# A change to a kernel

A Trainium2 kernel in Tile for eight cores. Each change is traced through the code before it is run; then its result is given, and at the end why.

## The inputs

From the reference program:

~~~python
D_MODEL = 1024
BATCH = 1
SEQ = 256
DEPTH = 2
EPS = 1e-6
Q_BLOCK = 128
RET_HEADS = 4
RET_DK = 128
RET_DV = 256
RET_CHUNK = 128
DIFF_HEADS = 8
DIFF_DH = 64
MLA_HEADS = 16
MLA_Q_LORA = 256
MLA_KV_LORA = 128
MLA_NOPE = 64
MLA_ROPE = 32
MLA_V = 64
ROPE_THETA = 10000.0
REL_BUCKETS = 32
REL_MAX_DIST = 128
D_FF = 4 * D_MODEL
N_BRANCH = 3
RET_QK_W = RET_HEADS * RET_DK
RET_V_W = RET_HEADS * RET_DV
DIFF_QK_W = 2 * DIFF_HEADS * DIFF_DH
DIFF_V_W = DIFF_HEADS * 2 * DIFF_DH
MLA_QH = MLA_NOPE + MLA_ROPE
MLA_KVH = MLA_NOPE + MLA_V
MLA_V_W = MLA_HEADS * MLA_V
IN_SPLITS = (RET_QK_W, RET_QK_W, RET_V_W, RET_V_W,
             DIFF_QK_W, DIFF_QK_W, DIFF_V_W,
             MLA_Q_LORA, MLA_KV_LORA, MLA_ROPE,
             N_BRANCH * D_MODEL)
D_IN = sum(IN_SPLITS)
kernel_name = 'hybrid_gated_retention_diffattn_mla_block'
_drawn_inputs = setup_float32
def setup_float32(seed: int = 0) -> dict:
    key = jax.random.key(0)
    ks = jax.random.split(key, 32)
    f32 = jnp.float32
    def w(k, shape, fan_in):
        return jax.random.normal(k, shape, f32) * fan_in ** -0.5
    def gain(k, shape):
        return 1.0 + 0.05 * jax.random.normal(k, shape, f32)
    L = DEPTH
    return {
        'x': jax.random.normal(ks[0], (BATCH, SEQ, D_MODEL), f32),
        'rel_bias': 0.5 * jax.random.normal(ks[1], (REL_BUCKETS, DIFF_HEADS), f32),
        'pre_mix_g': gain(ks[2], (L, D_MODEL)),
        'w_in': w(ks[3], (L, D_MODEL, D_IN), D_MODEL),
        'w_ret_o': w(ks[4], (L, RET_V_W, D_MODEL), RET_V_W),
        'lambda_q1': 0.1 * jax.random.normal(ks[5], (L, DIFF_DH), f32),
        'lambda_k1': 0.1 * jax.random.normal(ks[6], (L, DIFF_DH), f32),
        'lambda_q2': 0.1 * jax.random.normal(ks[7], (L, DIFF_DH), f32),
        'lambda_k2': 0.1 * jax.random.normal(ks[8], (L, DIFF_DH), f32),
        'diff_subln_g': gain(ks[9], (L, 2 * DIFF_DH)),
        'w_diff_o': w(ks[10], (L, DIFF_V_W, D_MODEL), DIFF_V_W),
        'mla_q_norm_g': gain(ks[11], (L, MLA_Q_LORA)),
        'w_mla_uq': w(ks[12], (L, MLA_Q_LORA, MLA_HEADS * MLA_QH), MLA_Q_LORA),
        'mla_kv_norm_g': gain(ks[13], (L, MLA_KV_LORA)),
        'w_mla_ukv': w(ks[14], (L, MLA_KV_LORA, MLA_HEADS * MLA_KVH), MLA_KV_LORA),
        'w_mla_o': w(ks[15], (L, MLA_V_W, D_MODEL), MLA_V_W),
        'w_out': w(ks[16], (L, D_MODEL, D_MODEL), D_MODEL),
        'post_mix_g': gain(ks[17], (L, D_MODEL)),
        'pre_mlp_g': gain(ks[18], (L, D_MODEL)),
        'w_up': w(ks[19], (L, D_MODEL, D_FF), D_MODEL),
        'w_down': w(ks[20], (L, D_FF, D_MODEL), D_FF),
        'post_mlp_g': gain(ks[21], (L, D_MODEL)),
    }
def setup_float32(seed=0):
    import zlib
    import numpy as np
    out = dict(_drawn_inputs(seed))
    spreads = {}
    factors = {'mla_q_norm_g': 5.84, 'mla_kv_norm_g': 3.135}
    for name, (base, spread) in spreads.items():
        noise = np.random.default_rng([zlib.crc32(name.encode()), seed]).standard_normal(out[name].shape)
        drawn = base * np.exp(spread * noise) if base else spread * noise
        out[name] = __import__('jax').numpy.asarray(drawn.astype(out[name].dtype))
    for name, factor in factors.items():
        out[name] = (out[name] * factor).astype(out[name].dtype)
    return out
def setup_inputs():
    return {k: jnp.asarray(v).astype(jnp.bfloat16) for k, v in setup_float32(0).items()}
~~~

## The kernel

This version passes the check below. Parts that the changes do not touch are left out, as marked.

~~~python
import math
import ml_dtypes
import numpy as np
import concourse.bass as bass
from concourse import mybir
BF = mybir.dt.bfloat16
F32 = mybir.dt.float32
F16 = mybir.dt.float16
FR = mybir.dt.float32r
AF = mybir.ActivationFunctionType
OP = mybir.AluOpType
GROUPS = [list(range(8))]
EPS = 1e-6
NEG = -1e30
C8 = ("core_a", "core_b", "hbm")
OFF_RQ, OFF_RK, OFF_RV, OFF_RG = 0, 512, 1024, 2048
OFF_DQ, OFF_DK, OFF_DV = 3072, 4096, 5120
OFF_LAT, OFF_GATE = 6144, 6560
def input_shard_spec():
    return {
        "w_ret_o": (None, None, C8),
        "w_diff_o": (None, None, C8),
        "w_mla_o": (None, None, C8),
        "w_out": (None, C8, None),
        "w_up": (None, None, C8),
        "w_down": (None, C8, None),
        "w_mla_uq": (None, None, C8),
        "w_mla_ukv": (None, None, C8),
    }
def _consts():
# ... lines 31 to 74 left out
    for r in range(8):
        cols = np.concatenate([np.arange(16 * r, 16 * r + 16), 128 + np.arange(16 * r, 16 * r + 16)])
        kt[r, :, 0:32] = np.tile(mt[0:32], (2, 1))[:, cols]
        kt[r, :, 32:64] = np.tile(mt[32:64], (2, 1))[:, cols]
    return bf.astype(ml_dtypes.bfloat16), fc.astype(np.float16), mt.astype(f), dt.astype(np.float16), kt
LOG = []
class Sched:
    HOP = {"same": 0.12, "cross": 0.22}
    def __init__(self, banks):
        self.free = {}
        self.chains = []
        self.ev = {}
        self.banks = [[0.0, i] for i in range(banks)]
        self.dma = 0.0
        self.filler = None
    def add(self, prio, gen, t0=0.0):
        self.chains.append(dict(prio=prio, gen=gen, ready=t0, pend=t0, eng=None, cur=None, waiting=None))
# ... lines 92 to 109 left out
    def shared(self, kw, eng):
        return max((t + 0.15 for b in kw.get("rd", kw.get("free", ())) for e, t in b.acc.items() if e != eng), default=0.0)
# ... lines 112 to 160 left out
            eng, dur, fn = c["pick"]
            kw = c["cur"][4]
            if eng == "PE" and self.filler is not None:
                self.filler(self.free.get(eng, 0.0), st)
            self.free[eng] = st + dur
            LOG.append((round(st,2), round(st+dur,2), eng, c["prio"], getattr(c["gen"],"__name__","?"), round(c["ready"],2)))
            for b in kw.get("alloc", ()):
                self.banks.sort()
                b.i = self.banks.pop(0)[1]
            fn()
            end = st + dur
            for b in kw.get("rd", kw.get("free", ())):
                b.acc[eng] = end
            for b in kw.get("free", ()):
                self.banks.append([end, b.i])
            if kw.get("side"):
                c["pend"] = max(c["pend"], end)
            else:
                c["ready"] = end
                c["pend"] = max(c["pend"], end)
                c["eng"] = eng
            if "post" in kw:
                kw["post"](end)
            if not self.advance(c):
                live.remove(c)
        return max(self.free.values())
PRIO = {
    "pre": [4.58, 3.61, 5.2, 0.63],
    "lat": [0.06, 2.18, -0.28, -0.07],
    "vals": [4.31, -0.21, 1.65, 5.05],
    "diff_in": [5.06, 2.25, -0.36, -0.6],
    "diff": [-0.62, 4.81, -0.19, 0.85],
    "mla": [4.33, 3.56, 0.4, 0.93],
    "ret": [0.4, 4.82, 1.56, 3.4],
    "gates": [4.08, 5.17, 3.29, 3.44],
    "wo": [4.21, 2.5, 4.44, 3.05],
    "outp": [0.23, 1.46, 4.99, 0.22],
    "post_mix": [0.38, 0.69, 4.56, 4.58],
    "mlp": [-0.21, 0.4, 4.61, -0.81],
    "down": [0.13, 2.0, 5.25, 4.71],
}
ORDER = [["lat", "s1", "dq", "ml", "dk", "s5", "s2", "rv", "s6", "rt", "s3", "dv", "rqk", "rg", "gg", "out", "o", "s4", "up", "down"],
         ["lat", "dq", "rg", "ml", "gg", "rqk", "dk", "dv", "o", "rv", "out", "up", "down"]]
class Bk:
    i = None
    def __init__(self):
        self.acc = {}
def kernel(tc, ins, outs):
    nc = tc.nc
    out = outs[0]
    pid = nc.sync.partition_id()
    pidv = nc.vector.partition_id()
    pida = nc.scalar.partition_id()
    nc.scalar.preload_act_table_set("natural_log_exp_and_others")
    bf_np, fc_np, mt_np, dt_np, kt_np = _consts()
    d_bf = nc.inline_tensor(bf_np, name="k_bf")
    d_fc = nc.inline_tensor(fc_np, name="k_fc")
    d_mt = nc.inline_tensor(mt_np, name="k_mt")
    d_dt = nc.inline_tensor(dt_np, name="k_dt")
    d_kt = nc.inline_tensor(kt_np, name="k_kt")
    scratch = nc.dram_tensor("bias_scratch", [128, 384], BF)
    from contextlib import ExitStack
    es = ExitStack()
    es_c = ExitStack()
    with es:
        es.enter_context(es_c)
        cp = es.enter_context(tc.sbuf_pool(name="cp", bufs=1))
        ps = es.enter_context(tc.psum_pool(name="ps", bufs=1))
        cache = {}
        def T(name, shape, dtype=F32):
            if name not in cache:
                cache[name] = cp.tile(list(shape), dtype, name=name)
            return cache[name]
        NB = 7
        BANK = [ps.tile([128, 512], F32, name=f"bank{i}") for i in range(8)]
        SC = Sched(NB)
        def pv(b, shape=(128, 512), dtype=F32):
            a = BANK[b.i][:]
            if dtype != F32:
                a = a.bitcast(dtype)
            n = 1
            for s in shape[1:]:
                n *= s
            a = a[0:shape[0], 0:n]
            if len(shape) == 3:
                a = a.rearrange("p (a b) -> p a b", b=shape[2])
            elif len(shape) == 4:
                a = a.rearrange("p (a b c) -> p a b c", b=shape[2], c=shape[3])
            return a
        def PE(n, cols, fn, **kw):
            return ("op", "PE", n * max(0.026, cols * 0.000514), fn, kw)
        def AC(cols, fn, extra=0.0, **kw):
            return ("op", "ACT", 0.1 + cols / 1200 + extra, fn, kw)
        def DV(cols, fn, rate=1, **kw):
            return ("op", "DVE", 0.07 + cols / (960 * rate), fn, kw)
        def CP(o, i, cols, scale=None, **kw):
            if scale is None:
                alt = lambda: nc.vector.tensor_copy(o(), i())
            else:
                alt = lambda: nc.vector.tensor_scalar(out=o(), in0=i(), scalar1=scale, scalar2=None, op0=OP.mult)
            kw["alt"] = [("DVE", 0.07 + cols / 960, alt)]
            return ("op", "ACT", 0.1 + cols / 1200, lambda: act(o(), i(), AF.Copy, **({} if scale is None else dict(scale=scale))), kw)
        def PO(dur, fn, **kw):
            return ("op", "POOL", dur, fn, kw)
        def act(o, i, f, **kw):
            return nc.scalar.activation(out=o, in_=i, func=f, **kw)
        tt = nc.vector.tensor_tensor
        ts = nc.vector.tensor_scalar
        stt = nc.vector.scalar_tensor_tensor
        mm = nc.tensor.matmul
        cpv = nc.vector.tensor_copy
        RV = [{}, {}]
        FIN = [None, None]
        sem_of, box = {}, {}
        def open_block(l):
            es_c.close()
            new = []
            def buf(ll, key, shape, dtype, shared=True):
                nm = "_".join(str(k) for k in key)
                RV[ll][key] = T(f"rv_{nm}" + ("" if shared else f"_{ll}"), shape, dtype)
                new.append((ll, key))
            for t in range(2):
                if l == 1:
                    buf(0, ("e4", t), [128, 1024], BF, False)
                buf(l, ("h", t), [128, 8, 128], BF)
                buf(l, ("lat", t), [128, 8, 64], FR)
                for b in range(3):
                    buf(l, ("e1", b, t), [128, 8, 128], BF)
# ... lines 289 to 293 left out
        def open_final():
            es_c.close()
            for t in range(2):
                FIN[t] = T(f"rv_e1_0_{t}", [128, 8, 128], BF)
            start_block([("fin", t) for t in range(2)], "sf")
        def start_block(new, stream):
            aps = [dst(k) for k in new]
            box["cc"] = es_c.enter_context(tc.collective(replica_groups=GROUPS, shared_outs=aps, sems=len(new), stream=stream))
            for k, r in zip(new, box["cc"].sems):
                sem_of[k] = r
        def dst(key):
            return FIN[key[1]][:].rearrange("p a b -> p (a b)") if key[0] == "fin" else RV[key[0]][key[1]][:]
        def SEND(key, src, pat="R p f -> S p R f", kind="repeat"):
            def fn():
                cc, d, r = box["cc"], dst(key), sem_of[key]
                inc = cc.remote_dma_broadcast_einops(d, src(), remote_sem=r, **{kind: pat}, **(dict(sizes={"m": 16}) if "(m j)" in pat else {}))
                cc.wait_inc(r, inc, acquire=[d])
            def post(end):
                st = slot(end + 0.45, 0.73)
                SC.ev["rv", key] = (st + 0.73 + 0.25, "x")
            return PO(0.15, fn, side=True, post=post)
        queued = []
        def slot(at, us):
            st = max([at] + [q[0] + q[1] for q in queued[-8:] if q[3] <= at] + [b + u for b, u in sent[-4:]])
            sent.append((st, us))
            for q in queued[-8:]:
                if q[3] > at:
                    q[0] += us
                    if q[2] in SC.ev:
                        SC.ev[q[2]] = (SC.ev[q[2]][0] + us, "x")
            SC.dma = max(SC.dma, st) + us
            return st
        sent = []
        loads, ends, every = [], [], []
        def ld(o, i, us, depth=3):
            def fn():
                with nc.allow_non_contiguous_dma(reason="one column of a small table"):
                    d = nc.sync.dma_start(out=o(), in_=i())
                if depth > 7:
                    return
                if len(loads) >= depth:
                    tc.add_manual_dep(d.ins, loads[-depth].ins.name,
                                      mybir.DependencyInfo(mybir.DependencyClass.Sync, mybir.DependencyReason.DATA),
                                      reason="few loads in flight")
                loads.append(d)
            return us, fn
        def LD(ev, o, i, us, depth=3):
            us, fn = ld(o, i, us, depth)
            def post(end):
                st = max(end + 0.65, SC.dma)
                SC.dma = st + us
                queued.append([st, us, ev, end + 0.65])
                every.append(st + us + 0.9)
                if depth < 8:
                    ends.append(st + us + 0.9)
                SC.ev[ev] = (st + us + 1.0, "x")
                SC.free["SP"] = max(end, ends[-depth] if depth < 8 and len(ends) >= depth else 0.0, every[-8] if len(every) > 7 else 0.0)
            return ("op", "SP", 0.46 if us < 1.2 else 0.72, fn, dict(side=True, post=post))
        W = [{}, {}]
        def loader(l):
            w = W[l]
            A = ins["w_in"][l].rearrange("(kt p) n -> p kt n", p=128)
            depth = 3 if l else 4
            def halves(key, o, i, us):
                n = o().shape[1] // 2
                for k in range(2):
                    yield LD((key, l) if k else (key, l, "half"), lambda: o()[:, k * n:k * n + n], lambda: i()[:, k * n:k * n + n],
                             us / 2, depth)
            def cols(key, o, off, n=128, mul=None):
                yield from halves(key, o, lambda: A[:, :, bass.ds((pid * 128 if mul is None else mul) + off, n)], 1.456)
            def after(key):
                return ("wait", ("done", key, 0)) if l else ("join",)
            w["lat"] = T("wlat", [128, 8, 416], BF)
            w["dqk"] = T("wdqk", [128, 2, 8, 128], BF)
            w["v"] = T("wv", [128, 8, 384], BF)
            w["rqk"] = T("wrqk", [128, 2, 8, 128], BF)
            w["g"] = T("wg", [128, 4, 8, 128], BF)
            seg = {}
            def segment(f):
                seg[f.__name__] = f
            @segment
            def lat():
                yield after("lat")
                for i in range(2):
                    yield LD(("lat", i, l), lambda: w["lat"][:, i * 4:i * 4 + 4], lambda: A[:, i * 4:i * 4 + 4, OFF_LAT:OFF_GATE], 1.29)
            @segment
            def dq():
                yield after("dqk")
                yield from cols("dq", lambda: w["dqk"][:, 0], OFF_DQ)
            @segment
            def dk():
                yield after("dqk")
                yield from cols("dk", lambda: w["dqk"][:, 1], OFF_DK)
            @segment
            def s1():
                if l == 0:
                    yield from small
            @segment
            def s2():
                if l == 0:
                    yield ("wait", "brow")
                    yield LD("scratch", lambda: scratch[:, :], lambda: brow[:, 0:384], 0.28, 8)
            @segment
            def s3():
                if l == 0:
                    sv = scratch[:, :].flatten()[127:127 + 128 * 383].rearrange("(q l) -> q l", l=383)[:, 0:256]
                    yield ("wait", "scratch")
                    yield LD("bias", lambda: B[:], lambda: sv, 0.18, 8)
            @segment
            def s4():
                if l == 0:
                    yield from small2[:3]
            @segment
            def s5():
                if l == 0:
                    yield from small2[3:]
            @segment
            def s6():
                if l == 0:
                    yield LD("mt", lambda: mt[64:128, :], lambda: d_mt[:, :], 0.2, 8)
            @segment
            def dv():
                yield after("v")
                yield from cols("dv", lambda: w["v"][:, :, 0:128], OFF_DV)
            @segment
            def rv():
                yield after("v")
                yield from cols("rv", lambda: w["v"][:, :, 128:384], OFF_RV, 256, (pid // 2) * 256)
            @segment
            def ml():
                w["uq"] = T(f"wuq{l}", [128, 2, 192], BF)
                yield LD(("uq", l), lambda: w["uq"][:], lambda: ins["w_mla_uq"][l].rearrange("(kt p) n -> p kt n", p=128), 0.55, 8)
                w["ukv"] = T(f"wukv{l}", [128, 256], BF)
                yield LD(("ukv", l), lambda: w["ukv"][:], lambda: ins["w_mla_ukv"][l], 0.2, 8)
            @segment
            def rqk():
                yield after("rqk")
                yield from cols("rq", lambda: w["rqk"][:, 0], OFF_RQ, 128, (pid // 2) * 128)
                yield from cols("rk", lambda: w["rqk"][:, 1], OFF_RK, 128, (pid // 2) * 128)
            @segment
            def rt():
                if l == 0:
                    yield LD("fc", lambda: fc[:], lambda: d_fc[:, :], 0.38, 8)
                    yield LD("dmask", lambda: dmask[:], lambda: d_dt[bass.ds(pid // 2, 1)].rearrange("a p q -> (a p) q"), 0.28, 8)
            @segment
            def rg():
                yield after("g")
                yield from cols("rg", lambda: w["g"][:, 0], OFF_RG)
            @segment
            def gg():
                yield after("g")
                for b in range(3):
                    yield from cols(f"g{b}", lambda: w["g"][:, 1 + b], OFF_GATE + 1024 * b)
            @segment
            def o():
                yield after("o")
                w["o"] = T("wo", [128, 3, 8, 128], BF)
                for b, nm in enumerate(("w_diff_o", "w_ret_o", "w_mla_o")):
                    yield from halves(f"o{b}", lambda: w["o"][:, b], lambda: ins[nm][l].rearrange("(p kt) n -> p kt n", p=128), 0.76)
            @segment
            def out():
                yield after("out")
                w["out"] = T("wout", [128, 1024], BF)
                yield LD(("out", l), lambda: w["out"][:], lambda: ins["w_out"][l], 0.76)
            @segment
            def up():
                w["up"] = T(f"wup{l}", [128, 8, 512], BF)
                up = ins["w_up"][l].rearrange("(kt p) n -> p kt n", p=128)
                for i in range(4):
                    yield LD(("up", i, l), lambda: w["up"][:, i * 2:i * 2 + 2], lambda: up[:, i * 2:i * 2 + 2], 0.8, depth)
            @segment
            def down():
                w["down"] = T(f"wdown{l}", [128, 4, 1024], BF)
                dn = ins["w_down"][l].rearrange("(kt p) n -> p kt n", p=128)
                for i in range(4):
                    yield LD(("down", i, l), lambda: w["down"][:, i:i + 1], lambda: dn[:, i:i + 1], 0.8, depth)
            for nm in ORDER[l]:
                yield from seg[nm]()
            if l:
                yield ("wait", ("done", "lat", 1, 0), ("done", "lat", 1, 1))
                yield LD("gt", lambda: w["lat"][:].rearrange("p a b -> p (a b)")[:, 0:1024],
                         lambda: ins["post_mlp_g"][1:2, :].to_broadcast([128, 1024]), 0.76, 8)
            yield ("set", ("loads", l))
        xrow = T("xrow", [32, 1024], BF)
        x0 = ins["x"][0]
        for t in range(2):
            nc.sync.dma_start(out=xrow[t * 16:t * 16 + 16, :], in_=x0[bass.ds(pid * 16 + 128 * t, 16), :])
        cb = T("cb", [128, 1024], BF)
        nc.scalar.dma_start(out=cb[:], in_=d_bf[:, :])
        gv = [T("gv0", [16, 128], BF), T("gv1", [48, 128], BF), T("gv2", [8, 128], BF)]
        def gl(i, row, n, nm):
            return gv[i][row:row + n, :], ins[nm][:, :].flatten().rearrange("(r c) -> r c", c=128)
        nc.scalar.dma_start(out=gv[0][:], in_=gl(0, 0, 16, "pre_mix_g")[1])
        small = [LD("s0", lambda: gl(2, 2, 4, "mla_q_norm_g")[0], lambda: gl(2, 2, 4, "mla_q_norm_g")[1], 0.05, 8),
                 LD("s1", lambda: gl(2, 6, 2, "mla_kv_norm_g")[0], lambda: gl(2, 6, 2, "mla_kv_norm_g")[1], 0.05, 8),
                 LD("s2", lambda: gl(2, 0, 2, "diff_subln_g")[0], lambda: gl(2, 0, 2, "diff_subln_g")[1], 0.05, 8)]
        small2 = [LD(f"t{i}", lambda i=i, nm=nm: gl(1, 16 * i, 16, nm)[0], lambda i=i, nm=nm: gl(1, 16 * i, 16, nm)[1], 0.05, 8)
                  for i, nm in enumerate(("post_mix_g", "pre_mlp_g", "post_mlp_g"))]
        ident = cb[:, 0:128]
        ones = cb[:, 128:256]
        sel = cb[:, 256:272]
        prot = cb[:, 272:400]
        ohot = cb[0:33, 432:815]
        fc = T("fc", [128, 512], F16)
        mt = T("mt", [128, 256])
        dmask = T("dmask", [128, 384], F16)
        ktab = T("ktab", [128, 64])
        lamv = T("lamv", [8, 64], BF)
        rbv = T("rbv", [33, 1], BF)
        nc.vector.memset(rbv[:], NEG)
        small.append(LD("ktab", lambda: ktab[64:128, :], lambda: d_kt[bass.ds(pid, 1)].rearrange("a p q -> (a p) q"), 0.1, 8))
        with nc.allow_non_contiguous_dma(reason="one column of a small table"):
            nc.scalar.dma_start(out=rbv[0:32, :], in_=ins["rel_bias"][:, bass.ds(pida, 1)])
        small2 += [LD(f"l{i}", lambda i=i: lamv[2 * i:2 * i + 2, :], lambda nm=nm: ins[nm][:, :], 0.05, 8)
                   for i, nm in enumerate(("lambda_q1", "lambda_q2", "lambda_k1", "lambda_k2"))]
        open_block(0)
        es.enter_context(tc.manual_schedule(engines={mybir.EngineType.PE, mybir.EngineType.Activation,
                                                     mybir.EngineType.DVE, mybir.EngineType.Pool,
                                                     mybir.EngineType.SP}))
        def fill(a, b):
            gap = b - a
            if a < 20.0:
                return
            n = min(int((gap - 0.2) * 0.75 / 0.131), 48)
            for _ in range(max(n, 0)):
                mm(BANK[7][:, 0:256], lhsT=ident, rhs=cb[:, 0:256], start=True, stop=True)
        epsb = T("epsb", [128, 1])
        nc.vector.memset(epsb[:], EPS)
# ... lines 522 to 531 left out
        twos = twos_t[:]
        LS = [T(f"lsend{t}", [128, 4, 16], FR) for t in range(2)]
        for t in range(2):
            nc.vector.memset(LS[t][:].bitcast(F32), 0.0)
        x = [T(f"x{t}", [128, 8, 16]) for t in range(2)]
        G = T("G", [128, 72])
        cmask = T("cmask", [128, 256])
        nc.vector.memset(cmask[:, 0:128], 0.0)
        onef = T("onef", [64, 128])
        nc.vector.memset(onef[:], 1.0)
        brow = T("dp1", [128, 2, 256], BF)[:].rearrange("p a b -> p (a b)")
        nc.vector.memset(brow[:, 383:384], 0.0)
        B = T("B", [128, 256], BF)
        neglam = T("neglam", [128, 2])
        rcos, rsin = fc[:, 0:256], fc[:, 256:512]
        def gain(base):
            return G[:, base:base + 8].unsqueeze(2).to_broadcast([128, 8, 16])
        def bc(a):
            return a.unsqueeze(1).to_broadcast([128, 8, 16])
        def two(a, p=128):
            return a.unsqueeze(1).to_broadcast([p, 2, 128])
        def tsl(t):
            return slice(t * 128, t * 128 + 128)
        def setup():
            b1, b2 = Bk(), Bk()
            def f():
                xt = pv(b1, (128, 8, 32), BF)
                for fb in range(8):
                    nc.tensor.transpose(xt[:, fb, :], xrow[:, fb * 128:(fb + 1) * 128], ident[0:32, 0:32])
            yield PE(8, 32, f, alloc=[b1])
            def f():
                nc.tensor.transpose(pv(b2, (128, 16), BF), gv[0][:], ident[0:16, 0:16])
            yield PE(1, 72, f, alloc=[b2])
            for t in range(2):
                yield DV(128, lambda: cpv(x[t][:], pv(b1, (128, 8, 32), BF)[:, :, t * 16:t * 16 + 16]), free=[b1] if t else [])
            yield DV(16, lambda: cpv(G[:, 0:16], pv(b2, (128, 16), BF)), free=[b2])
            yield ("set", "x")
        def gains(i, n, o, evs):
            b = Bk()
            yield ("wait", *evs)
            yield PE(1, n, lambda: nc.tensor.transpose(pv(b, (128, n), BF), gv[i][:], ident[0:n, 0:n]), alloc=[b])
            yield DV(n, lambda: cpv(G[:, o:o + n], pv(b, (128, n), BF)), free=[b])
            yield ("set", ("G", i))
        def tables():
            b1 = Bk()
            yield ("wait", "x")
            yield DV(128, lambda: cpv(cmask[:, 128:256], cb[:, 832:960]))
            rbw = T("rbw", [33, 128], BF)
            yield DV(128, lambda: cpv(rbw[:], rbv[:].to_broadcast([33, 128])))
            yield PE(1, 383, lambda: mm(pv(b1)[:, 0:383], lhsT=rbw[:], rhs=ohot, start=True, stop=True), alloc=[b1])
            yield DV(383, lambda: cpv(brow[:, 0:383], pv(b1)[:, 0:383]), free=[b1])
            yield ("set", "brow")
        def lambdas():
            b2, b3 = Bk(), Bk()
            yield ("wait", ("G", 2), "l0", "l1", "l2", "l3")
            yield PE(1, 8, lambda: nc.tensor.transpose(pv(b2, (64, 8), BF), lamv[:], ident[0:8, 0:8]), alloc=[b2])
            lamt, lprod, lexp = T("lamt", [64, 8]), T("lprod", [64, 4]), T("lexp", [128, 4])
            yield DV(8, lambda: cpv(lamt[:], pv(b2, (64, 8), BF)), free=[b2])
            yield DV(8, lambda: tt(out=lprod[:], in0=lamt[:, 0:4], in1=lamt[:, 4:8], op=OP.mult))
            yield PE(1, 16, lambda: mm(pv(b3)[:, 0:4], lhsT=onef[:], rhs=lprod[:], start=True, stop=True), alloc=[b3])
            yield AC(4, lambda: act(lexp[:], pv(b3)[:, 0:4], AF.Exp), free=[b3])
            def f():
                for l in range(2):
                    li = 0.8 - 0.6 * math.exp(-0.3 * l)
                    stt(out=neglam[:, l:l + 1], in0=lexp[:, 2 + l:3 + l], scalar=-li, in1=lexp[:, l:l + 1],
                        op0=OP.add, op1=OP.subtract)
                    ts(out=G[:, 64 + l:65 + l], in0=G[:, 64 + l:65 + l], scalar1=1.0 - li, scalar2=None, op0=OP.mult)
            yield DV(250, f)
            yield ("set", "lambdas")
        def mla_weights(l):
            w = W[l]
            yield ("wait", ("uq", l), ("ukv", l))
            w["uqr"] = T(f"uqr{l}", [128, 2, 2, 128], FR)
            w["ukvr"] = T(f"ukvr{l}", [128, 256], FR)
            u = w["uq"][:].rearrange("p k (h c) -> p k h c", h=2)
            yield PO(0.44, lambda: nc.gpsimd.tensor_copy(w["uqr"][:, :, :, 0:96], u))
            yield PO(0.2, lambda: nc.gpsimd.tensor_scalar(out=w["uqr"][:, :, :, 96:112], in0=u[:, :, :, 80:96], scalar1=-1.0,
                                                          scalar2=0.0, op0=OP.mult, op1=OP.add))
            yield PO(0.2, lambda: nc.gpsimd.tensor_copy(w["uqr"][:, :, :, 112:128], u[:, :, :, 64:80]))
            yield PO(0.35, lambda: nc.gpsimd.tensor_copy(w["ukvr"][:], w["ukv"][:]))
            yield ("set", ("mw", l))
        def lat_weights(l):
            w = W[l]
            yield ("wait", ("lat", 0, l), ("lat", 1, l))
            w["latt"] = T("wlatt", [128, 8, 128], BF)
            def f():
                e = nc.gpsimd if l else nc.vector
                for k in range(2):
                    o = k * 32
                    e.tensor_copy(w["latt"][:, :, o:o + 32], w["lat"][:, :, 384:416])
                    e.tensor_scalar(out=w["latt"][:, :, 64 + o:80 + o], in0=w["lat"][:, :, 400:416], scalar1=-1.0, scalar2=0.0,
                                    op0=OP.mult, op1=OP.add)
                    e.tensor_copy(w["latt"][:, :, 80 + o:96 + o], w["lat"][:, :, 384:400])
            yield PO(1.4, f) if l else DV(500, f)
            yield ("set", ("latw", l))
        S = {}
        def sumsq(src, t, b, extra=None, rd=()):
            sq = T(f"sq{t}", [128, 8, 16], BF)
            yield AC(128, lambda: act(sq[:], src(), AF.Square), rd=rd)
            def f():
                if extra is not None:
                    mm(pv(b)[:, 0:16], lhsT=ones, rhs=extra[:], start=True, stop=False)
                for fb in range(8):
                    mm(pv(b)[:, 0:16], lhsT=ones, rhs=sq[:, fb, :], start=fb == 0 and extra is None, stop=fb == 7)
            yield PE(8, 16, f, alloc=[b])
        def expln(src, n, nm, e, cols, free=()):
            L, r = T(nm + "L", [128, cols]), T(nm + "r", [128, cols])
            yield AC(cols, lambda: act(L[:], src(), AF.Ln, scale=1.0 / n, bias=epsb[:]), 0.09, free=free, rd=free[-1:])
            yield AC(cols, lambda: act(r[:], L[:], AF.Exp, scale=e))
        def pre(l, t):
            yield ("wait", ("xdone", l, t) if l else "x")
            xg, xhl = T(f"xg{t}", [128, 8, 16]), T(f"xhl{t}", [128, 8, 2, 16], BF)
# ... lines 644 to 649 left out
            yield ("set", ("xhl", l, t))
            yield from expln(lambda: pv(b)[:, 0:16], 1024, f"pre{t}", -0.5, 16)
            r = T(f"pre{t}r", [128, 16])
            yield DV(128, lambda: tt(out=h[:], in0=xg[:], in1=bc(r[:]), op=OP.mult))
            yield SEND((l, ("h", t)), lambda: h[:].rearrange("p f j -> p (f j)"))
            def f():
                for k, e in enumerate((eps2, eps2h)):
                    stt(out=em[:, k * 16:k * 16 + 16], in0=pv(b)[:, 0:16], scalar=(2 - k) * EPS / 1024, in1=e[:],
                        op0=OP.mult, op1=OP.add)
            yield DV(100, f, free=[b])
            yield ("set", ("em", l, t))
        def lat(l, t):
            w = W[l]
            yield ("wait", ("xhl", l, t), ("latw", l))
            b, b2 = Bk(), Bk()
            xhl = T(f"xhl{t}", [128, 8, 2, 16], BF)
            def f():
                lp = pv(b, (128, 5, 32))
                for s in range(5):
                    o = lp[:, s, :] if s < 3 else lp[64:128, s, :]
                    for kt in range(8):
                        lw = w["lat"][:, kt, s * 128:s * 128 + 128] if s < 3 else w["latt"][:, kt, (s - 3) * 64:(s - 2) * 64]
                        mm(o, lhsT=lw, rhs=xhl[:, kt].rearrange("p a j -> p (a j)"), start=kt == 0, stop=kt == 7)
            yield PE(40, 32, f, alloc=[b])
# ... lines 674 to 676 left out
            def f():
                v = pv(b, (128, 5, 2, 16))
                cpv(lo[:, 0:3], v[:, 0:3, 1])
                cpv(lo[64:128, 3:5], v[64:128, 3:5, 1])
            yield DV(150, f)
            def f():
                v = pv(b, (128, 5, 2, 16))
                tt(out=u[:, 0:3], in0=v[:, 0:3, 0], in1=lo[:, 0:3], op=OP.add)
                tt(out=u[64:128, 3:5], in0=v[64:128, 3:5, 0], in1=lo[64:128, 3:5], op=OP.add)
# ... lines 686 to 688 left out
            def f():
                m, em = pv(b2), T(f"em{t}", None)
                for o, wt, parts in ((0, ones, (0, 1)), (16, twos, (2,))):
                    mm(m[:, o:o + 16], lhsT=wt, rhs=em[:, o:o + 16], start=True, stop=False)
                    for k in parts:
                        mm(m[:, o:o + 16], lhsT=wt, rhs=sq[:, k, :], start=False, stop=k == parts[-1])
# ... lines 695 to 700 left out
            def f():
                kt = ktab[64:128, :].rearrange("p (a t j) -> p a t j", a=2, t=2)
                g = nc.gpsimd.tensor_tensor
                g(out=k1[64:128, :], in0=u[64:128, 3, :], in1=kt[:, 0, t], op=OP.mult)
                g(out=k2[64:128, :], in0=u[64:128, 4, :], in1=kt[:, 1, t], op=OP.mult)
                g(out=k1[64:128, :], in0=k1[64:128, :], in1=k2[64:128, :], op=OP.add)
                g(out=LS[t][64:128, 3, :], in0=k1[64:128, :], in1=T(f"pre{t}r", [128, 16])[64:128, :], op=OP.mult)
            yield PO(0.6, f, side=True)
            def f():
                for s in range(3):
                    g = G[:, 66 + 2 * l + s:67 + 2 * l + s] if s < 2 else G[:, 70 + l:71 + l]
                    stt(out=LS[t][:, s, :], in0=u[:, s, :], scalar=g, in1=r[:, 0:16] if s < 2 else r[:, 16:32],
                        op0=OP.mult, op1=OP.mult)
# ... lines 714 to 717 left out
        def hv(l, t):
            return RV[l]["h", t][:].rearrange("p r (f j) -> p f r j", f=8)
        def proj(o, wt, l, t):
            for kt in range(8):
                mm(o, lhsT=wt[:, kt, :], rhs=hv(l, t)[:, kt], start=kt == 0, stop=kt == 7)
        DQK = T("dqk", [128, 2, 256], BF)
        RK = T("rk", [128, 256], BF)
        MK = T("mk", [128, 2, 256], FR)
        def arrive(l, t):
            if l and t == 0:
                yield ("wait", ("sent", 0, 0, 1), ("sent", 0, 1, 1), ("sent", 0, 2, 1))
            yield ("wait", ("rv", (l, ("h", t))))
            yield ("set", ("hT", l, t))
        def diff_in(l, t):
            w = W[l]
            yield ("wait", ("hT", l, t), ("dq", l), ("dk", l))
            b = Bk()
            def f():
                for i in range(2):
                    proj(pv(b, (128, 2, 128))[:, i, :], w["dqk"][:, i], l, t)
            yield PE(16, 128, f, alloc=[b])
            yield ("set", ("done", "dqk", l, t))
            yield CP(lambda: DQK[:, :, tsl(t)], lambda: pv(b, (128, 2, 128)), 256, 0.125 ** 0.5, free=[b])
            yield ("set", ("dqk", l, t))
        def vals(l, t):
            w = W[l]
            yield ("wait", ("hT", l, t))
            hc = T(f"hc{t}", [128, 8, 128], BF)
            for i in range(2):
                def f(e):
                    e.tensor_copy(hc[:, i * 4:i * 4 + 4, :].rearrange("p f (r j) -> p f r j", r=8), hv(l, t)[:, i * 4:i * 4 + 4])
                yield DV(512, lambda: f(nc.vector), 4, side=True, alt=[("POOL", 0.56, lambda: f(nc.gpsimd))])
            yield ("join",)
            b = Bk()
            yield ("wait", ("dv", l), ("rv", l))
            def f():
                for kt in range(8):
                    mm(pv(b)[:, 0:384], lhsT=hc[:, kt, :], rhs=w["v"][:, kt, :], start=kt == 0, stop=kt == 7)
# ... lines 756 to 760 left out
        def sigm(e, b, lo, hi):
            n = hi - lo
            yield AC(n, lambda: act(e[:, lo:hi], pv(b)[:, lo:hi], AF.Exp, scale=-1.0))
            def f(g):
                g.tensor_scalar(out=e[:, lo:hi], in0=e[:, lo:hi], scalar1=1e18, scalar2=0.0, op0=OP.min, op1=OP.add)
            yield DV(n, lambda: f(nc.vector), 2, alt=[("POOL", 0.1 + n * 0.0009, lambda: f(nc.gpsimd))])
            yield AC(n, lambda: act(e[:, lo:hi], e[:, lo:hi], AF.Ln, bias=oneb[:]))
            yield AC(n, lambda: act(e[:, lo:hi], e[:, lo:hi], AF.Exp, scale=-1.0))
        def gates0(l, t):
            w = W[l]
            yield ("wait", ("hT", l, t), ("rg", l))
            b = Bk()
            e = T(f"ge{t}", [128, 512])
# ... lines 774 to 785 left out
            yield DV(1, lambda: None, free=[b2])
        def gates(l, t):
            if l == 0:
                yield from gates0(l, t)
                return
            w = W[l]
            yield ("wait", ("hT", l, t), ("rg", l), ("g0", l), ("g1", l), ("g2", l))
            b = Bk()
            e = T(f"ge{t}", [128, 512])
# ... lines 795 to 802 left out
        def softmax(Sv, n, bias, scale, nm, t, frees, l=0):
# ... lines 804 to 814 left out
            def f():
                nc.vector.reciprocal(rr[:], ss[:])
                if nm == "d":
                    tt(out=rr[:, 1:2], in0=rr[:, 1:2], in1=neglam[:, l:l + 1], op=OP.mult)
            yield DV(100, f)
            for c in range(2):
                def f(e):
                    e.tensor_scalar(out=dg[:, c, :], in0=ident, scalar1=rr[:, c:c + 1], scalar2=0.0, op0=OP.mult, op1=OP.add)
                yield DV(100, lambda: f(nc.vector), side=True, alt=[("POOL", 0.25, lambda: f(nc.gpsimd))])
            yield ("join",)
        def diff(l, t):
            n = 128 * (t + 1)
            yield ("wait", ("dqk", l, 0), ("dqk", l, t), "bias", "lambdas")
            bs = [Bk(), Bk()]
            def f():
                for c in range(2):
                    mm(pv(bs[c])[:, 0:n], lhsT=DQK[c * 64:c * 64 + 64, 0, tsl(t)], rhs=DQK[c * 64:c * 64 + 64, 1, 0:n],
                       start=True, stop=True)
# ... lines 833 to 836 left out
            def f():
                for kb in range(t + 1):
                    for c in range(2):
                        mm(pv(b)[:, kb * 128:kb * 128 + 128], lhsT=p[:, c, kb * 128:kb * 128 + 128], rhs=dg[:, c, :],
                           start=c == 0, stop=c == 1)
# ... lines 842 to 846 left out
            def f():
                for kb in range(t + 1):
                    mm(pv(o)[:, 0:128], lhsT=T(f"v{kb}", None)[:, 0:128], rhs=at[:, kb * 128:kb * 128 + 128],
                       start=kb == 0, stop=kb == t)
# ... lines 851 to 860 left out
            yield ("set", ("sent", l, 0, t))
        def ret(l, t):
            w = W[l]
            n = 128 * (t + 1)
            yield ("wait", ("hT", l, t), ("rq", l), ("rk", l), "fc", "dmask")
            b, b2 = Bk(), Bk()
            def f():
                for i in range(2):
                    proj(pv(b, (128, 2, 128))[:, i, :], w["rqk"][:, i], l, t)
# ... lines 870 to 881 left out
            def f():
                for kb in range(t + 1):
                    for i, r in enumerate((t1, t2)):
                        mm(pv(b3)[:, kb * 128:kb * 128 + 128], lhsT=RK[:, tsl(kb)], rhs=r[:, 0], start=i == 0, stop=i == 1)
# ... lines 886 to 890 left out
            def f():
                for hh in range(2):
                    for kb in range(t + 1):
                        mm(pv(o, (128, 2, 128))[:, hh, :], lhsT=T(f"v{kb}", None)[:, 128 + hh * 128:256 + hh * 128],
                           rhs=at[:, kb * 128:kb * 128 + 128], start=kb == 0, stop=kb == t)
# ... lines 896 to 899 left out
            def f():
                for hh in range(2):
                    mm(pv(m)[:, 0:128], lhsT=ones, rhs=sq[:, hh, :], start=hh == 0, stop=hh == 1)
# ... lines 903 to 907 left out
            def f(e):
                e.tensor_tensor(out=ra[:], in0=ro[:], in1=T(f"rn{t}r", None)[:], op=OP.mult)
# ... lines 910 to 912 left out
        def mla(l, t):
            w = W[l]
            n = 128 * (t + 1)
            yield ("wait", ("rv", (l, ("lat", t))), ("mw", l), "mt")
            if l and t == 0:
                yield ("wait", ("sent", 0, 2, 1))
            lv = RV[l]["lat", t][:].rearrange("p r (s j) -> p s r j", s=4)
            lc = T(f"lc{t}", [128, 128], BF)
            def f():
                for i in range(2):
                    nc.gpsimd.tensor_copy(MK[64:128, i, tsl(t)].rearrange("p (r j) -> p r j", r=8), lv[64:128, 3])
            yield PO(0.5, f, side=True)
            def f(e):
                e.tensor_copy(lc[:].rearrange("p (r j) -> p r j", r=8), lv[:, 2])
            yield DV(128, lambda: f(nc.vector), side=True, alt=[("POOL", 0.23, lambda: f(nc.gpsimd))])
            b, b2, b3 = Bk(), Bk(), Bk()
            def f():
                for i in range(2):
                    mm(pv(b2, (128, 2, 128))[:, i, :], lhsT=w["ukvr"][:, i * 128:i * 128 + 128], rhs=lv[:, 2], start=True, stop=True)
            yield PE(3, 128, f, alloc=[b2])
            yield CP(lambda: MK[0:64, :, tsl(t)], lambda: pv(b2, (128, 2, 128))[0:64], 256, side=True, free=[b2])
            def f():
                for i in range(2):
                    for kt in range(2):
                        mm(pv(b, (128, 2, 128))[:, i, :], lhsT=w["uqr"][:, kt, i, :], rhs=lv[:, kt], start=kt == 0, stop=kt == 1)
            yield PE(6, 128, f, alloc=[b])
            Q = T(f"mq{t}", [128, 2, 128], FR)
# ... lines 940 to 947 left out
            def f():
                for i in range(2):
                    mm(pv(s, (128, 2, 256))[:, i, 0:n], lhsT=Q[:, i, :], rhs=MK[:, i, 0:n], start=True, stop=True)
            yield PE(2, n, f, alloc=[s])
            def f():
                mm(pv(b3)[:, 0:128].rearrange("p (h e) -> p h e", h=2), lhsT=lc[:],
                   rhs=w["ukv"][:].rearrange("p (h e) -> p h e", h=2)[:, :, 64:128], start=True, stop=True)
# ... lines 955 to 963 left out
            def f():
                for i in range(2):
                    for kb in range(t + 1):
                        mm(pv(b4, (128, 2, 256))[:, i, kb * 128:kb * 128 + 128], lhsT=p[:, i, kb * 128:kb * 128 + 128],
                           rhs=dg[:, i, :], start=True, stop=True)
# ... lines 969 to 972 left out
            def f():
                for i in range(2):
                    for kb in range(t + 1):
                        mm(pv(b5)[i * 64:i * 64 + 64, 0:128], lhsT=T(f"mv{kb}", None)[:, i * 64:i * 64 + 64],
                           rhs=at[:, i, kb * 128:kb * 128 + 128], start=kb == 0, stop=kb == t)
# ... lines 978 to 981 left out
            yield ("set", ("sent", l, 2, t))
        def wo(l, b, t):
            w = W[l]
            yield ("wait", ("rv", (l, ("e1", b, t))), ("ge", l, t), (f"o{b}", l))
            k = Bk()
            def f():
                for r8 in range(8):
                    mm(pv(k)[:, 0:128], lhsT=w["o"][:, b, r8, :], rhs=RV[l]["e1", b, t][:, r8, :], start=r8 == 0, stop=r8 == 7)
# ... lines 990 to 1008 left out
            if last:
                yield ("set", ("mg", l, t))
        def outp(l, t):
            w = W[l]
            yield ("wait", ("mg", l, t), ("out", l))
            snd = T(f"snd{t}", [128, 1024], BF)
            b = [Bk(), Bk()]
            for hf in range(2):
                yield PE(1, 512, lambda: mm(pv(b[hf]), lhsT=T(f"ms1{t}", None)[:], rhs=w["out"][:, hf * 512:hf * 512 + 512],
                                            start=True, stop=True), alloc=[b[hf]])
                yield CP(lambda: snd[:, hf * 512:hf * 512 + 512], lambda: pv(b[hf]), 512, free=[b[hf]], side=True)
            yield ("join",)
            yield ("set", ("done", "out", l, t))
            yield SEND((l, ("e2", t)), lambda: snd[:], "R (S p) f -> S (R p) f", "rearrange")
        def reduce(l, kind, t, b):
            yield ("wait", ("rv", (l, (kind, t))))
            def f():
                for fb in range(8):
                    mm(pv(b, (128, 8, 16))[:, fb, :], lhsT=RV[l][kind, t][:, fb * 128:fb * 128 + 128], rhs=sel, start=True, stop=True)
            yield PE(8, 16, f, alloc=[b])
        def post_mix(l, t):
            b, bm = Bk(), Bk()
            Y = lambda: pv(b, (128, 8, 16))
# ... lines 1032 to 1057 left out
        def opener():
            yield ("wait", ("xsent", 0, 0), ("xsent", 0, 1))
            yield PO(0.1, lambda: open_block(1))
            yield ("set", ("open", 0))
            yield ("wait", ("sent4", 1, 0), ("sent4", 1, 1))
            yield PO(0.1, open_final)
            yield ("set", "openf")
        def mlp(l, t):
            w = W[l]
            yield ("wait", ("rv", (l, ("x", t))), ("up", 2, l), ("up", 3, l))
            xv = RV[l]["x", t][:].rearrange("p r (f j) -> p f r j", f=8)
            b = S.setdefault(("ub", l, t), [Bk(), Bk()])
            for half in range(2):
                for i in range(2):
                    ct = half * 2 + i
                    def f():
                        for kt in range(8):
                            mm(pv(b[half], (128, 2, 128))[:, i, :], lhsT=w["up"][:, kt, ct * 128:ct * 128 + 128], rhs=xv[:, kt],
                               start=kt == 0, stop=kt == 7)
                    yield PE(8, 128, f, alloc=[] if i else [b[half]])
                yield ("set", ("ups", l, t, half))
        def mlp_act(l, t, half):
            yield ("wait", ("ups", l, t, half))
            b = S["ub", l, t][half]
            us, ur = T(f"us{t}", [128, 4, 128], BF), T(f"ur{half}{t}", [128, 2, 128], BF)
            yield AC(256, lambda: act(ur[:], pv(b, (128, 2, 128)), AF.Relu), free=[b])
            yield DV(256, lambda: tt(out=us[:, half * 2:half * 2 + 2], in0=ur[:], in1=ur[:], op=OP.mult), 2)
            yield ("set", ("us", l, t, half))
        def mlp_down(l, t):
# ... lines 1087 to 1090 left out
            b = [Bk(), Bk()]
            yield ("wait", ("down", 2, l), ("down", 3, l), ("rv", (l, ("e2", t))))
            def part(hf, cts):
                def f():
                    for ct in cts:
                        mm(pv(b[hf]), lhsT=us[:, ct, :], rhs=w["down"][:, ct, hf * 512:hf * 512 + 512], start=ct == 0, stop=ct == 3)
                return f
            for hf in range(2):
# ... lines 1099 to 1112 left out
            Y = lambda: pv(bk, (128, 8, 16))
# ... lines 1114 to 1124 left out
        def final(t):
            xhl = T(f"xhl{t}", [128, 8, 2, 16], BF)
            wl = W[1]["lat"][:].rearrange("p a b -> p (a b)")
            yg = wl[:, 1024 + t * 1024:2048 + t * 1024]
            bf = [Bk(), Bk()]
            yield ("wait", ("x12", t), "gt")
            def f():
                for fb in range(8):
                    mm(pv(bf[fb // 4], (16, 512))[:, fb % 4 * 128:fb % 4 * 128 + 128], lhsT=xhl[:, fb, 0, :], rhs=ident,
                       start=fb % 4 == 0, stop=False)
            yield PE(8, 128, f, alloc=bf)
            bk, bm = Bk(), Bk()
# ... lines 1137 to 1139 left out
                yield DV(512, lambda: tt(out=yg[:, hf * 512:hf * 512 + 512], in0=RV[1]["e4", t][:, hf * 512:hf * 512 + 512],
                                         in1=wl[:, hf * 512:hf * 512 + 512], op=OP.mult), 2, side=True)
            yield ("wait", ("r4", 1, t))
            yield AC(128, lambda: act(sq[:], pv(bk, (128, 8, 16)), AF.Square), free=[bk])
            def f():
                mm(pv(bm)[:, 0:16], lhsT=ones, rhs=T(f"e4q{t}", None)[:], start=True, stop=False)
                for fb in range(8):
                    mm(pv(bm)[:, 0:16], lhsT=ones, rhs=sq[:, fb, :], start=False, stop=fb == 7)
            yield PE(9, 16, f, alloc=[bm])
            mL, r, selr = T(f"plL{t}", [128, 16]), T(f"plr{t}", [128, 16]), T(f"selr{t}", [128, 16], BF)
            yield AC(16, lambda: act(mL[:], pv(bm)[:, 0:16], AF.Ln, scale=1.0 / 1024), free=[bm])
            yield AC(16, lambda: act(r[:], mL[:], AF.Exp, scale=-0.5))
            yield DV(16, lambda: tt(out=selr[:], in0=sel, in1=r[:], op=OP.mult))
            yield ("join",)
            fs = T(f"snd{t}", None)[0:16, :]
            for hf in range(2):
                yield PE(1, 512, lambda: mm(pv(bf[hf], (16, 512)), lhsT=selr[:], rhs=yg[:, hf * 512:hf * 512 + 512],
                                            start=False, stop=True))
                yield CP(lambda: fs[:, hf * 512:hf * 512 + 512], lambda: pv(bf[hf], (16, 512)), 512, free=[bf[hf]], side=True)
            yield ("join",)
            yield ("wait", "openf")
            yield SEND(("fin", t), lambda: fs, "R p f -> S (R p) f")
        def done(l):
            for k in ("lat", "dqk", "v", "rqk", "g", "o", "out"):
                for j in (("o0", "o1", "o2") if k == "o" else (k,)):
                    yield ("wait", ("done", j, l, 0), ("done", j, l, 1))
                yield ("set", ("done", k, l))
        SC.free["SP"] = 10.6
        SC.dma = 11.76
        T0 = 11.5
        SC.filler = fill
        SC.add(0, loader(0), 10.6)
        SC.add(0, setup(), T0)
        SC.add(0.6, tables(), 12.8)
        SC.add(2.9, lambdas(), T0)
        SC.add(3, gains(1, 48, 16, ("t0", "t1", "t2")), T0)
        SC.add(0.5, gains(2, 8, 64, ("s0", "s1", "s2")), T0)
        for l in range(2):
            SC.add(8, mla_weights(l), T0)
            SC.add(1, lat_weights(l), T0)
            for t in range(2):
                for nm, g in (("pre", pre), ("lat", lat), ("vals", vals), ("diff_in", diff_in), ("diff", diff), ("mla", mla),
                              ("ret", ret), ("gates", gates), ("outp", outp), ("post_mix", post_mix), ("mlp", mlp), ("down", mlp_down)):
                    SC.add(l * 10 + PRIO[nm][2 * l + t], g(l, t))
                SC.add(l * 10, arrive(l, t))
                for half in range(2):
                    SC.add(l * 10, mlp_act(l, t, half))
                for b in range(3):
                    SC.add(l * 10 + PRIO["wo"][2 * l + t], wo(l, b, t))
        SC.add(0, done(0))
        SC.add(0, opener())
        def second():
            yield ("wait", ("loads", 0))
            yield from loader(1)
        SC.add(0, second())
        end = SC.run()
        print("modelled", end)
        [print("EV", round(v[0],2), k) for k, v in sorted(SC.ev.items(), key=lambda z: z[1][0])]
        [print("OP", *o) for o in LOG]
        for t in range(2):
            nc.sync.dma_start(out=out[0, tsl(t), :], in_=dst(("fin", t)))
~~~

## The check

Each version is built for the chip and then run in the instruction-level simulator with its race detector on. The run must end, and the outputs must be finite and agree with the reference within bounds. A version can fail by a data race, a semaphore race, a deadlock, NaN or inf, wrong values, a read of memory that it has not written, or a refusal by the build. The simulator fills memory that was never written with NaN and refuses most reads of bytes that still belong to an earlier tile. Tile gives a tile its slot at its first write; tiles of one tag take their slots in the order in which the code first writes them, while other ready work may be reordered; a deadlock over slots is found when the kernel is built. The race detector takes semaphore waits and drains, with what follows from them, as order. Queue order serves between TensorE's matmuls and transposes, except in the row-tile case below; on another engine it does not order a compute instruction's write after an earlier compute instruction's read, whatever the distance. It also counts as data races, when nothing orders them, two engines on one PSUM bank and 32-partition quadrant, reads included; two matmuls from different row tiles of one tiling mode into one bank and quadrant; and two Pool instructions in which different Q7 cores both read or both write the same 16 partitions, the cores being counted from each operand's start partition. A wait on an engine's compute instruction covers its earlier compute instructions. Most reads of SBUF or PSUM bytes last written under another tensor's name are refused, padding included.

## Change 1, to the kernel above

~~~diff
--- before.py
+++ after.py
@@ -185,22 +185,22 @@
                 live.remove(c)
         return max(self.free.values())
 PRIO = {
-    "pre": [4.58, 3.61, 5.2, 0.63],
-    "lat": [0.06, 2.18, -0.28, -0.07],
-    "vals": [4.31, -0.21, 1.65, 5.05],
-    "diff_in": [5.06, 2.25, -0.36, -0.6],
-    "diff": [-0.62, 4.81, -0.19, 0.85],
-    "mla": [4.33, 3.56, 0.4, 0.93],
-    "ret": [0.4, 4.82, 1.56, 3.4],
-    "gates": [4.08, 5.17, 3.29, 3.44],
-    "wo": [4.21, 2.5, 4.44, 3.05],
-    "outp": [0.23, 1.46, 4.99, 0.22],
-    "post_mix": [0.38, 0.69, 4.56, 4.58],
-    "mlp": [-0.21, 0.4, 4.61, -0.81],
-    "down": [0.13, 2.0, 5.25, 4.71],
+    "pre": [4.49, 4.88, 1.11, 3.33],
+    "lat": [1.75, 3.48, 5.41, 3.36],
+    "vals": [1.58, 1.49, -0.6, 5.46],
+    "diff_in": [5.84, 4.55, 3.2, 3.73],
+    "diff": [0.52, 0.04, 2.67, 1.52],
+    "mla": [2.2, 2.85, 1.76, 1.33],
+    "ret": [0.11, 5.34, 4.35, -0.16],
+    "gates": [2.54, 5.76, 5.32, 5.38],
+    "wo": [0.99, 2.98, 4.92, 0.68],
+    "outp": [4.61, 5.04, 0.49, -0.21],
+    "post_mix": [0.32, -0.5, 3.48, 4.64],
+    "mlp": [0.53, 4.74, 2.04, -0.26],
+    "down": [1.5, -0.27, 5.64, 2.96],
 }
-ORDER = [["lat", "s1", "dq", "ml", "dk", "s5", "s2", "rv", "s6", "rt", "s3", "dv", "rqk", "rg", "gg", "out", "o", "s4", "up", "down"],
-         ["lat", "dq", "rg", "ml", "gg", "rqk", "dk", "dv", "o", "rv", "out", "up", "down"]]
+ORDER = [["lat", "dq", "s1", "dk", "s2", "s6", "ml", "rv", "s5", "s3", "rt", "dv", "rg", "rqk", "gg", "o", "out", "s4", "up", "down"],
+         ["lat", "ml", "dq", "dk", "gg", "rv", "rqk", "dv", "rg", "up", "down", "out", "o"]]
 class Bk:
     i = None
     def __init__(self):
@@ -474,10 +474,9 @@
                 yield LD("gt", lambda: w["lat"][:].rearrange("p a b -> p (a b)")[:, 0:1024],
                          lambda: ins["post_mlp_g"][1:2, :].to_broadcast([128, 1024]), 0.76, 8)
             yield ("set", ("loads", l))
-        xrow = T("xrow", [32, 1024], BF)
+        xrow = T("xrow", [16, 2, 1024], BF)
         x0 = ins["x"][0]
-        for t in range(2):
-            nc.sync.dma_start(out=xrow[t * 16:t * 16 + 16, :], in_=x0[bass.ds(pid * 16 + 128 * t, 16), :])
+        nc.sync.dma_start(out=xrow[:], in_=x0.rearrange("(t r j) d -> r j t d", t=2, r=8)[bass.ds(pid, 1)].rearrange("r j t d -> (r j) t d"))
         cb = T("cb", [128, 1024], BF)
         nc.scalar.dma_start(out=cb[:], in_=d_bf[:, :])
         gv = [T("gv0", [16, 128], BF), T("gv1", [48, 128], BF), T("gv2", [8, 128], BF)]
@@ -556,9 +555,10 @@
             b1, b2 = Bk(), Bk()
             def f():
                 xt = pv(b1, (128, 8, 32), BF)
-                for fb in range(8):
-                    nc.tensor.transpose(xt[:, fb, :], xrow[:, fb * 128:(fb + 1) * 128], ident[0:32, 0:32])
-            yield PE(8, 32, f, alloc=[b1])
+                for t in range(2):
+                    for fb in range(8):
+                        nc.tensor.transpose(xt[:, fb, t * 16:t * 16 + 16], xrow[:, t, fb * 128:(fb + 1) * 128], ident[0:16, 0:16])
+            yield PE(16, 32, f, alloc=[b1])
             def f():
                 nc.tensor.transpose(pv(b2, (128, 16), BF), gv[0][:], ident[0:16, 0:16])
             yield PE(1, 72, f, alloc=[b2])
@@ -1164,11 +1164,11 @@
                 for j in (("o0", "o1", "o2") if k == "o" else (k,)):
                     yield ("wait", ("done", j, l, 0), ("done", j, l, 1))
                 yield ("set", ("done", k, l))
-        SC.free["SP"] = 10.6
-        SC.dma = 11.76
-        T0 = 11.5
+        SC.free["SP"] = 10.15
+        SC.dma = 11.3
+        T0 = 11.3
         SC.filler = fill
-        SC.add(0, loader(0), 10.6)
+        SC.add(0, loader(0), 10.15)
         SC.add(0, setup(), T0)
         SC.add(0.6, tables(), 12.8)
         SC.add(2.9, lambdas(), T0)
~~~

### Trace

**Step 1. The hunks.**
- `PRIO`: all thirteen rows get new numbers. They reach only `SC.add(...)`, so they alter emission order, which of the seven banks a `Bk` receives, and which `alt` engine is picked.
- `ORDER`: both lists are permuted. This alters the order of loads on SP, and of `T(...)` calls inside segments.
- `xrow` goes from [32, 1024] to [16, 2, 1024] BF, and one DMA replaces two.
- `setup`: 16 transposes of [16, 128] replace 8 of [32, 128], into the same bank `b1`. The modelled count becomes 16.
- Clock constants: `SC.free["SP"]`, `SC.dma`, `T0` and the loader's start. Only the model reads them.

**Step 2. Does the new DMA bring the right rows?**
In `"(t r j) d -> r j t d"` with t=2, r=8, 256 rows give j=16. Row index is 128t + 16r + j. `[bass.ds(pid, 1)]` leaves [1, 16, 2, 1024] at offset 16·pid rows, and `"r j t d -> (r j) t d"` merges a size-1 axis.
- pid 0: j=0 takes rows 0 and 128; j=15 takes 15 and 143.
- pid 3: j=0 takes 48 and 176.
- pid 7: j=15 takes 127 and 255, the last row.

The old form read `pid * 16 + 128 * t` onward, the same rows. The destination is a whole tile of 16 partitions with 4096 contiguous bytes each. Its partition axis is dim 0, and later dims stay within the row, as the Trainium skill's SBUF page requires of an operand. All bytes of `xrow` are written. Nothing is out of bounds.

**Step 3. Are the transposes legal, and do they land where the copies read?**
Input `xrow[:, t, fb * 128:(fb + 1) * 128]` is [16, 128]; the identity is `ident[0:16, 0:16]`; the output is [128, 16]. Shapes agree.
- t=0, fb=0: BF elements 0 to 15 of the bank.
- t=0, fb=7: 224 to 239.
- t=1, fb=3: 112 to 127.
- t=1, fb=7: 240 to 255, ending at byte 512 of 2048.

The Trainium skill's PSUM page says a 2-byte transpose writes pairs as one word, so runs must be even and start on 4 bytes. Each run has 16 elements and starts at byte 64·fb + 32·t. Both hold, and no run touches a neighbour.
The page also says such a transpose clears the bank's bits. Nothing accumulates here, so earlier data stays intact.
All sixteen have operands starting at partition 0, so they share one row tile and queue order serves. The DVE copy reads `[:, :, t * 16:t * 16 + 16]` and obtains feature fb·128+p of token j, as before. `free=[b1] if t else []` still frees after the second copy. Closed.

**Step 4. Does `xrow` still fit?**
It grows from 2048 to 4096 bytes per partition. The total cannot be formed from the printed lines; growth is 2 KiB. No other printed line uses `xrow`, so no stale two-index view remains.

**Step 5. Can the layer-0 load order starve or deadlock?**
The new list holds the same twenty names. The loader is one chain, so a wait in a segment blocks everything behind it.
- `s2` waits on "brow". `tables` needs "x", `rbv` and `cb`. "x" comes from `setup`, which reads `xrow`, `cb` and `gv[0]`, all issued before the loader. No cycle.
- `s3` waits on "scratch", set by `s2`, which still precedes it.
- `lambdas` waits on l0 to l3 from `s5` and `("G", 2)` from `s1`. Both are present.
- `rt`, `rqk`, `gg`, `o`, `out` only use `("join",)` at l=0.

`brow` lives in the tile "dp1", presumably also diff's probability tile for t=1. `diff` waits on "bias", which follows "scratch", which reads `brow`. So even diff(0,1) cannot overwrite it before that DMA is issued.

**Step 6. `s1` now follows `dq`: can `lat` read `ktab` first?**
`lat` reads `ktab[64:128, :]` and `G[:, 66 + 2 * l + s:...]`. `G` is filled by `gains(2, ...)`, which waits on s0 to s2. Any waits that protect those reads would be in lines left out of `lat`. No printed line shows an unguarded read, so no failure follows; this remains a residual risk.

**Step 7. Layer-1 load order.**
It holds the same thirteen names. `gg` now comes third among the weight loads that wait on layer 0; `after("g")` waits on `("done", "g", 0)`. `done(0)` sets lat, dqk, v, rqk, g, o, out in turn, from layer-0 consumers alone. Layer 0 needs no layer-1 load, so the loader cannot wait on itself. Loading g0 before rg is harmless, since gates(1, t) waits on all four. `up` and `down` use names `wup1` and `wdown1`, with no reuse to protect. `out` before `o` merely waits for the later done event first.

**Step 8. Can a new priority let layer 1, tile 0 overwrite what layer 0, tile 1 still reads?**
This is the hazard to check, since the data of tile 0 do not depend on those of tile 1. Shared across tiles are `DQK`, `RK`, `MK` and `v{kb}`. `arrive(1, 0)` waits on `("sent", 0, 0, 1)`, `("sent", 0, 1, 1)` and `("sent", 0, 2, 1)` before setting hT, on which diff_in, vals and ret wait. `mla(1, 0)` has its own wait on `("sent", 0, 2, 1)` before touching `MK`. These are events, not priorities. Closed.

**Step 9. Remote sends and blocks.**
`open_block(1)` waits on xsent for both tiles. Those need the merged branches, hence every layer-0 h, lat, e1 and e2 send. `open_final` waits on both sent4 events, and `final` waits on "openf". No permitted priority can place a layer-0 send in the wrong collective among the printed paths. Every core emits the same sequence, so send order matches.

**Step 10. Banks and alternative engines.**
Seven banks cycle through `alloc` and `free`, and bank 7 belongs to `fill`, whose output has no reader. In the printed parts, allocations come after the chain's entry waits: `mlp_down`, `outp`, `final`, `diff`. A stall of the scheduler would need hidden holds in `gates0` or `wo`. An `alt` changes DVE to Pool only for SBUF operands, among them `hc`, `lc`, `dg`, `e`. The `lc` copy reads slot s=2 and the `MK` copy reads `lv[64:128, 3]`; different bytes, so two Pool cores do not read the same data. For Pool reads of `ident`, every operand starts at partition 0, so cores agree among those reads.

**Step 11. Forecast.**
No printed line leads to a fault. The riskiest new access is the sixteen half-width transposes into one bank, closed by `xt[:, fb, t * 16:t * 16 + 16]`, whose runs are even, aligned and disjoint. The remaining doubt is unseen: waits inside `lat` and bank holds under the new priorities. The change is expected to pass.

Verdict before the run: it passes the check (chance of passing: 82 in 100).

### Result

The version passed the check.

## Why change 1 passed

A near version read memory that it had not written, or went out of bounds:

~~~text
concourse.bass_interp.WorkerFailure: Worker process crashed during simulation: 1 (exit code 1), 3 (exit code 1), 4 (exit code 1), 6 (exit code 1), 7 (exit code 1), 8 (exit code 1)
Worker 1 raised ValueError: xrow_115: access pattern [[16384, 2], [1, 16384]] at element offset 0, with 2-byte elements, spans bytes [0, 32768) of each partition, counted from the tensor's first byte there, but the tensor's bytes there are [0, 2048). On trn2 a run past the end does not wrap into the next partition: it lands on whatever is allocated after the tensor in the same one. Keep the access inside the tensor, or allocate one tensor that covers the whole range
[cut]
~~~

From that version to this one (the hunks that bear on the fault; one other is left out):

~~~diff
--- before.py
+++ after.py
@@ -475,8 +475,7 @@
                          lambda: ins["post_mlp_g"][1:2, :].to_broadcast([128, 1024]), 0.76, 8)
             yield ("set", ("loads", l))
-        xrow = T("xrow", [32, 1024], BF)
+        xrow = T("xrow", [16, 2, 1024], BF)
         x0 = ins["x"][0]
-        nc.sync.dma_start(out=xrow[:].rearrange("(t j) d -> t j d", t=2),
-                          in_=x0.rearrange("(t r j) d -> r t j d", t=2, r=8)[bass.ds(pid, 1)].rearrange("r t j d -> (r t) j d"))
+        nc.sync.dma_start(out=xrow[:], in_=x0.rearrange("(t r j) d -> r j t d", t=2, r=8)[bass.ds(pid, 1)].rearrange("r j t d -> (r j) t d"))
         cb = T("cb", [128, 1024], BF)
         nc.scalar.dma_start(out=cb[:], in_=d_bf[:, :])
@@ -557,7 +556,8 @@
             def f():
                 xt = pv(b1, (128, 8, 32), BF)
-                for fb in range(8):
-                    nc.tensor.transpose(xt[:, fb, :], xrow[:, fb * 128:(fb + 1) * 128], ident[0:32, 0:32])
-            yield PE(8, 32, f, alloc=[b1])
+                for t in range(2):
+                    for fb in range(8):
+                        nc.tensor.transpose(xt[:, fb, t * 16:t * 16 + 16], xrow[:, t, fb * 128:(fb + 1) * 128], ident[0:16, 0:16])
+            yield PE(16, 32, f, alloc=[b1])
             def f():
                 nc.tensor.transpose(pv(b2, (128, 16), BF), gv[0][:], ident[0:16, 0:16])
~~~

The place most likely to break was the single load that replaces two. One DMA must fill both token groups, and on its SBUF side a DMA takes the partition from dim 0 alone, as the Trainium skill's DMA page states.

The near version kept `xrow` at [32, 1024] and viewed it with `xrow[:].rearrange("(t j) d -> t j d", t=2)`. Dim 0 then steps 16 rows, and j, a later dim, steps whole rows. The message shows that pattern, `[[16384, 2], [1, 16384]]`: 16·1024 = 16384 elements, 32768 bytes inside a partition where the tensor has 2048. The run was refused.

Here `xrow = T("xrow", [16, 2, 1024], BF)` puts t on the free axis, so `out=xrow[:]` is the whole tile: 16 partitions, 2·1024·2 = 4096 bytes each. The source `"(t r j) d -> r j t d"` with `bass.ds(pid, 1)` gives rows 128t + 16·pid + j, the rows that the two old loads brought.

The transposes follow the new layout: `xt[:, fb, t * 16:t * 16 + 16]` writes disjoint runs of even length that start on 4 bytes, as step 3 found, and the unchanged copies read those columns.

On a chip. No chip run of this version is shown, and a pass in the simulator leaves that open.

The trace in hindsight. The forecast was right. Step 2 decided it, with step 3 for the transposes: whole-tile destination, partitions on dim 0, rows 128t + 16·pid + j. The SBUF page's rule that step 2 cites is worded for compute engines; the form for DMAs is on the DMA page.

Two details are off without bearing on the result. In step 5, `rt` yields no `("join",)` at all. In step 7, `gg` is the fourth waiting segment, after `lat`, `dq` and `dk`; it is third only if the shared `dqk` event is counted once.

Step 8's conclusion stands: the guard `if l and t == 0` covers tile 0, the case that the step asks about. Its list of shared tiles omits `mv{kb}`, which `mla` reads for every `kb` up to t; the wait at the head of mla(1, 0) serves for it too.

Step 10 is right about `ident` only for the `dg` copies among themselves, which take it whole; against a Pool operand that starts at 64 the cores do not agree. Its "different bytes" does not answer the check's rule as worded, which speaks of 16 partitions: `lv[64:128, 3]` starts at 64, so if the `lc` copy goes to Pool, cores 0 and 4 both read partitions 64 to 79. The pass shows only that nothing was reported there.

Step 10 is also too narrow in "would need hidden holds in `gates0` or `wo`". In print, `final` holds both `bf` banks across `("wait", ("r4", 1, t))`, and the banks of `mlp` stay held until `mlp_act` frees them.

Steps 6, 9 and 10 rested partly on left-out lines of `lat`, `post_mix`, `gates0` and the scheduler. The pass settles, for the simulator, the doubts about `ktab`, bank holds and the space for `xrow`.

To carry over. When two DMAs into one SBUF tile are merged into one, check that the tile's partition axis is dim 0 of the destination pattern and that every later dim stays inside one partition's row; then check that each reader follows the new layout.
